# A change to a kernel

A Trainium2 kernel in Tile. Each change is traced through the code before it is run; then its result is given, and at the end why.

## The inputs

From the reference program:

~~~python
D_MODEL = 1024
BATCH = 1
SEQ = 1024
DEPTH = 2
DEC_BATCH = 8
DEC_SEQ = 4
PAST_LEN = 1024
PAGE_SIZE = 128
R_HEADS = 8
R_HEAD_DIM = 64
R_WIDTH = R_HEADS * R_HEAD_DIM
DECAY_LORA = 64
ICLR_LORA = 64
GATE_LORA = 128
SHIFT_W = 3 * R_WIDTH + DECAY_LORA + ICLR_LORA + GATE_LORA
A_HEADS = 8
KV_HEADS = 2
HEAD_DIM = 64
Q_WIDTH = A_HEADS * HEAD_DIM
KV_WIDTH = KV_HEADS * HEAD_DIM
GROUP = A_HEADS // KV_HEADS
WINDOW = 128
BLOCK = 128
ROPE_THETA = 10000.0
ATTN_SCALE = HEAD_DIM ** -0.5
IN_W = SHIFT_W + Q_WIDTH + 2 * KV_WIDTH + 2 * D_MODEL
D_FF = 4 * D_MODEL
ALPHA = (2 * DEPTH) ** 0.25
BETA = (8 * DEPTH) ** -0.25
LN_EPS = 1e-5
GN_EPS = 64e-5
kernel_name = 'rwkv7_swa_sink_gated_hybrid_step'
_drawn_inputs = setup_inputs
def setup_inputs(seed: int = 0) -> dict:
    key = jax.random.key(seed)
    ks = iter(jax.random.split(key, 32))
    f32 = jnp.float32
    nrm = lambda shape, s: jax.random.normal(next(ks), shape, f32) * s
    L = DEPTH
    wbuf = min(WINDOW, PAST_LEN)
    return {
        'x_prompt': nrm((BATCH, SEQ, D_MODEL), 1.0),
        'x_sample': nrm((DEC_BATCH, DEC_SEQ, D_MODEL), 1.0),
        'state_wkv': nrm((L, DEC_BATCH, R_HEADS, R_HEAD_DIM, R_HEAD_DIM), 0.5),
        'state_shift': nrm((L, DEC_BATCH, SHIFT_W), 1.0),
        'cache_k_win': nrm((L, DEC_BATCH, wbuf, KV_HEADS, HEAD_DIM), 1.0),
        'cache_v_win': nrm((L, DEC_BATCH, wbuf, KV_HEADS, HEAD_DIM), 1.0),
        'w_in': nrm((L, D_MODEL, IN_W), D_MODEL ** -0.5),
        'mu_shift': jax.random.uniform(next(ks), (L, SHIFT_W), f32),
        'decay_base': jax.random.uniform(next(ks), (L, R_WIDTH), f32, -6.0, -1.0),
        'decay_up': nrm((L, DECAY_LORA, R_WIDTH), 0.5 * DECAY_LORA ** -0.5),
        'iclr_base': nrm((L, R_WIDTH), 0.1),
        'iclr_up': nrm((L, ICLR_LORA, R_WIDTH), 0.5 * ICLR_LORA ** -0.5),
        'gate_up': nrm((L, GATE_LORA, R_WIDTH), GATE_LORA ** -0.5),
        'k_k': 0.85 + nrm((L, R_WIDTH), 0.05),
        'k_a': 1.0 + nrm((L, R_WIDTH), 0.05),
        'r_k': nrm((L, R_HEADS, R_HEAD_DIM), 0.1),
        'lnx_g': 1.0 + nrm((L, R_WIDTH), 0.05),
        'lnx_b': nrm((L, R_WIDTH), 0.02),
        'sinks': nrm((L, A_HEADS), 0.5),
        'w_br_rwkv': nrm((L, R_WIDTH, D_MODEL), BETA * R_WIDTH ** -0.5),
        'w_br_attn': nrm((L, Q_WIDTH, D_MODEL), BETA * Q_WIDTH ** -0.5),
        'w_out': nrm((L, D_MODEL, D_MODEL), BETA * D_MODEL ** -0.5),
        'ln1_g': 1.0 + nrm((L, D_MODEL), 0.05),
        'ln1_b': nrm((L, D_MODEL), 0.02),
        'w_ff_up': nrm((L, D_MODEL, D_FF), D_MODEL ** -0.5),
        'w_ff_down': nrm((L, D_FF, D_MODEL), BETA * D_FF ** -0.5),
        'ln2_g': 1.0 + nrm((L, D_MODEL), 0.05),
        'ln2_b': nrm((L, D_MODEL), 0.02),
    }
def setup_inputs(seed=0):
    import zlib
    import numpy as np
    out = dict(_drawn_inputs(seed))
    spreads = {}
    factors = {'r_k': 3.251, 'lnx_g': 8.0, 'lnx_b': 34.963, 'sinks': 189.93, 'w_br_attn': 2.927}
    for name, (base, spread) in spreads.items():
        noise = np.random.default_rng([zlib.crc32(name.encode()), seed]).standard_normal(out[name].shape)
        drawn = base * np.exp(spread * noise) if base else spread * noise
        out[name] = __import__('jax').numpy.asarray(drawn.astype(out[name].dtype))
    for name, factor in factors.items():
        out[name] = (out[name] * factor).astype(out[name].dtype)
    return out
~~~

## The kernel

This version passes the check below. Parts that the changes do not touch are left out, as marked.

~~~python
import math
from collections import deque
from contextlib import ExitStack
import numpy as np
import concourse.bass as bass
import concourse.tile as tile
from concourse import mybir
F32 = mybir.dt.float32
F32R = mybir.dt.float32r
I32 = mybir.dt.int32
AF = mybir.ActivationFunctionType
ALU = mybir.AluOpType
AX = mybir.AxisListType
L = 2
DM = 1024
TP = 1024
NB, NS = 8, 4
T = TP + NB * NS
KD = DM // 128
CH = [(0, 384), (384, 384), (768, 288)]
# ... lines 21 to 27 left out
Z_WA, Z_GD = 0, 1
Z_K, Z_R, Z_V = 2, 6, 10
Z_Q, Z_AK, Z_AV = 14, 18, 19
Z_GR, Z_GA = 20, 28
P_MU, P_KK, P_KA, P_RK, P_IB = 0, 14, 18, 22, 26
P_L1G, P_L1B, P_L2G, P_L2B = 30, 38, 46, 54
P_SINK, P_SINKS, P_DB, P_N = 62, 70, 71, 75
class Slots:
    def __init__(self, pool, name, n, nm):
        self.pool, self.name, self.nm = pool, name, nm
        self.free = [deque(range(n)) for _ in CH]
    def get(self, c, dtype=F32):
        j = self.free[c].popleft()
        tag = f"{self.name}{c}_{j}"
        t = self.pool.tile([128, CH[c][1]], dtype, tag=tag, name=self.nm(tag))
        return Slot(t, self, c, j)
class Slot:
# ... lines 45 to 49 left out
    def put(self):
        self.pool.free[self.c].append(self.j)
class Step:
    def __init__(self, l, pr, ci):
        self.l, self.pr, self.ci = l, pr, ci
        self.c0, self.n = CH[ci]
        self.np_ = min(self.n, TP - self.c0)
        self.nb = self.np_ // 128
        self.smp = self.np_ < self.n
class Kern:
    def __init__(self, tc, i, o, ctx):
        self.tc, self.nc, self.i, self.o = tc, tc.nc, i, o
        nc = tc.nc
# ... lines 63 to 69 stand in the diff
        self.pv = pool("psv", 1, space=bass.MemoryType.PSUM)
        self.pc = pool("psc", 3, space=bass.MemoryType.PSUM)
        self.dr = pool("dram", 1, space=bass.MemoryType.DRAM)
        self.n = 0
        def const(name, shape):
            t = self.cp.tile(list(shape), F32, tag=name, name=name)
            nc.sync.dma_start(out=t, in_=i[name])
            return t
        self.ident = const("ident", (128, 128))
        self.ones = const("ones", (128, 128))
        self.hsel = const("hsel", (128, 32))
# ... lines 81 to 105 stand in the diff
        return w
    def gemm(self, w, k0, rhs, n):
        nc = self.nc
        p = self.ps(self.mm, "mm")
        nk = len(rhs)
        for k in range(nk):
            hi, lo = rhs[k]
            wh, wl = w[:, 0, k0 + k, :], w[:, 1, k0 + k, :]
            for j, (a, b) in enumerate(((wh, hi), (wh, lo), (wl, hi))):
                nc.tensor.matmul(p[:, :n], lhsT=a, rhs=b[:, :n], start=(k == 0 and j == 0),
                                 stop=(k == nk - 1 and j == 2))
        return p
    def split(self, src, hi, lo):
        self.nc.scalar.copy(hi, src)
        self.nc.vector.tensor_tensor(lo, src, hi.bitcast(F32), op=ALU.subtract)
    def xr(self, c):
        return [(self.x[k][c][0].t, self.x[k][c][1].t) for k in range(KD)]
    def newton(self, pool, v, shape):
        nc = self.nc
        y = pool.tile(list(shape), F32, tag="nwy", name=self.nm("nwy"))
        u = pool.tile(list(shape), F32, tag="nwu", name=self.nm("nwu"))
        nc.vector.tensor_scalar(y.bitcast(I32), v.bitcast(I32), -0.5, MAGIC, op0=ALU.mult, op1=ALU.add)
        for _ in range(3):
            nc.vector.tensor_tensor(u, y, y, op=ALU.mult)
            nc.vector.scalar_tensor_tensor(u, u, -0.5, v, op0=ALU.mult, op1=ALU.mult)
            nc.vector.scalar_tensor_tensor(y, u, 1.5, y, op0=ALU.add, op1=ALU.mult)
        return y
    def layer_norm(self, tmp, small, acc, c, gcol, bcol, out=None):
        nc, par = self.nc, self.par
        c0, n = CH[c]
# ... lines 136 to 153 left out
        pv = self.ps(self.pg, "g")
# ... lines 155 to 168 left out
        pr = self.ps(self.pg, "g")
        for bi, (b, m) in enumerate(blks):
            nc.tensor.matmul(pr[:, b:b + m], lhsT=rb[0:m, bi, :], rhs=self.ident[0:m, 0:m], start=True, stop=True)
        for k in range(KD):
# ... lines 173 to 175 left out
            if out is None:
                hi, lo = self.outer.get(c, F32R), self.outer.get(c, F32R)
# ... lines 178 to 185 left out
    def attention(self, l):
        nc, tc, i, o = self.nc, self.tc, self.i, self.o
        with ExitStack() as ctx:
            ap = ctx.enter_context(tc.tile_pool(name=f"att{l}", bufs=1))
            ap2 = ctx.enter_context(tc.tile_pool(name=f"att2{l}", bufs=2))
# ... lines 191 to 206 left out
            def rope(zt, dst, scale):
                w = self.wload(i["w_in"][l, zt])
                raw = ap2.tile([128, T], F32, tag="qraw", name=self.nm("qraw"))
# ... lines 210 to 301 left out
            for g in range(2):
                sc = self.ps(self.pg, "g")
# ... lines 304 to 308 left out
                nc.tensor.matmul(sc[:, 128:160], lhsT=qs[:, 4 * g:4 * g + 4].rearrange("p e a c d -> p (e a c d)"),
                                 rhs=kf[:, TP:T], start=True, stop=True)
                p = softmax([sc[:, 0:160]], amask_s[:, g, :], self.par[:, P_SINKS:P_SINKS + 1], 160, 1)
                pt = self.ps(self.pg, "g")
                nc.tensor.transpose(pt[:, 0:128], p[:, 0, 0:128], self.ident)
                nc.tensor.transpose(pt[0:32, 128:256], p[:, 0, 128:160], self.ident)
                pT = ap3.tile([128, 512], F32, tag="pT", name=self.nm("pT"))
                nc.scalar.copy(pT[:, 0:128], pt[:, 0:128])
                nc.scalar.copy(pT[0:32, 128:256], pt[0:32, 128:256])
                for kv in range(2):
                    r = slice(64 * kv, 64 * kv + 64)
# ... lines 320 to 323 left out
                        b = 4 * g + b4
                        nc.tensor.matmul(po[r, b * 16:b * 16 + 16], lhsT=vc[:, b, r],
                                         rhs=pT[:, 32 * b4 + 16 * kv:32 * b4 + 16 * kv + 16],
                                         start=False, stop=(b4 == 3))
            ys = ap.tile([128, 4, 32], F32, tag="ys", name=self.nm("ys"))
# ... lines 329 to 334 stand in the diff
        for ci, (c0, n) in enumerate(CH):
            p = self.gemm(w, 0, self.xr(ci), n)
# ... lines 337 to 342 stand in the diff
            self.b1 = b1 = ctx.enter_context(tc.tile_pool(name=f"rw{l}", bufs=1))
            self.b2 = b2 = ctx.enter_context(tc.tile_pool(name=f"rw2{l}", bufs=2))
            self.b3 = ctx.enter_context(tc.tile_pool(name=f"rw3{l}", bufs=3))
            self.rd = ctx.enter_context(tc.tile_pool(name=f"rwd{l}", bufs=2, space=bass.MemoryType.DRAM))
# ... lines 347 to 404 stand in the diff
                    self.step_inv(steps[j + 1])
                if st.smp:
                    self.step_sample(st)
                self.step_post(st)
                if j + 2 < 12:
                    prep(j + 2)
                if st.ci == 2:
# ... lines 412 to 419 stand in the diff
        nc = self.nc
        c0, n = CH[ci]
        np_ = min(n, TP - c0)
        mu = self.par[:, P_MU + zt:P_MU + zt + 1]
        cz, shout = self.cz, self.shout
        nc.scalar.activation(out=out[:, :n], in_=p[:, :n], func=AF.Copy, scale=self.omu[:, zt:zt + 1])
        prev = self.zero1 if ci == 0 else cz[:, zt, ci - 1:ci]
        nc.vector.scalar_tensor_tensor(out[:, 1:np_], p[:, 0:np_ - 1], mu, out[:, 1:np_], op0=ALU.mult, op1=ALU.add)
        nc.vector.scalar_tensor_tensor(out[:, 0:1], prev, mu, out[:, 0:1], op0=ALU.mult, op1=ALU.add)
        last = cz[:, zt, ci:ci + 1] if ci < 2 else shout[:, zt, 0:1]
        nc.scalar.copy(last, p[:, np_ - 1:np_])
        if np_ < n:
            bt = lambda a: a[:, np_:n].rearrange("p (b t) -> p b t", b=8)
            nc.vector.scalar_tensor_tensor(bt(out)[:, :, 1:4], bt(p)[:, :, 0:3], mu, bt(out)[:, :, 1:4],
                                           op0=ALU.mult, op1=ALU.add)
            nc.vector.scalar_tensor_tensor(bt(out)[:, :, 0], self.ssh[:, zt, :], mu, bt(out)[:, :, 0],
                                           op0=ALU.mult, op1=ALU.add)
            nc.scalar.copy(shout[:, zt, 1:9], bt(p)[:, :, 3])
    def step_prep(self, st):
# ... lines 439 to 448 stand in the diff
        pl = t1("sg")
        nc.scalar.activation(out=pl[:, :n], in_=pw[:, :n], func=AF.Sigmoid, bias=pcol(P_DB))
        nc.vector.tensor_tensor_scan(pl[:, :np_], self.smask[:, :np_], pl[:, :np_], 0.0, op0=ALU.mult, op1=ALU.add)
        if smp:
            nc.vector.tensor_tensor_scan(pl[:, np_:n], self.smask[:, 384:416], pl[:, np_:n], 0.0,
                                         op0=ALU.mult, op1=ALU.add)
        pa = g()
        nc.tensor.matmul(pa[:, :n], lhsT=self.lup[64:128, fcol], rhs=self.la[64:128, c0:c0 + n], start=True, stop=True)
        a = t1("a")
        nc.scalar.activation(out=a[:, :n], in_=pa[:, :n], func=AF.Sigmoid, bias=pcol(P_IB))
        nch = np_ // 64
        eL = t1("eL", (128, 390), b3)
        st.eLp = eLp = eL[:, :nch * 65].rearrange("p (c t) -> p c t", t=65)
# ... lines 462 to 468 left out
                                 func=AF.Exp, scale=-C_DECAY)
        enL = t1("enL")
        nc.scalar.activation(out=enL[:, :n], in_=pl[:, :n], func=AF.Exp, scale=C_DECAY)
        rkk = st.rkk = t1("rkk", (128, 3, 256), b3)
        bk = t1("bk", (128, 3, 256))
# ... lines 474 to 482 stand in the diff
        nc.scalar.activation(out=sq[:, :n], in_=zk[:, :n], func=AF.Square, scale=pcol(P_KK))
        pn = g()
        for b in range(3):
            nc.tensor.matmul(pn[:, b * 32:b * 32 + 32], lhsT=sq[:, b * 128:b * 128 + 128], rhs=self.hsel,
# ... lines 487 to 489 left out
        rs = self.newton(b1, v.rearrange("p a b -> p (a b)"), (128, 6))
        rb = t1("sq")
        nc.vector.tensor_copy(rb.rearrange("p (b c) -> p b c", c=64), rs.unsqueeze(2).to_broadcast([128, 6, 64]))
        pb = g()
        for b in range(nb):
# ... lines 495 to 499 left out
        nc.vector.scalar_tensor_tensor(kk[:, :n], zk[:, :n], pcol(P_KK), pb[:, :n], op0=ALU.mult, op1=ALU.mult)
        mid = lambda t: t[:, 0:nb, 64:192].rearrange("p b (e c) -> p b e c", e=2)
        outer = lambda t: t[:, 0:nb, :].rearrange("p b (f c) -> p b f c", f=4)[:, :, 0:4:3, :]
        ch = lambda t: t[:, :np_].rearrange("p (b e c) -> p b e c", b=nb, e=2)
# ... lines 504 to 510 left out
        nc.scalar.activation(out=a[:, :n], in_=a[:, :n], func=AF.Identity, scale=pcol(P_KA), bias=self.oka[:, pr:pr + 1])
        km = a
        nc.vector.tensor_tensor(km[:, :n], zk[:, :n], a[:, :n], op=ALU.mult)
        nc.vector.tensor_tensor(mid(bk), ch(bb), ch(enL), op=ALU.mult)
        nc.vector.tensor_tensor(outer(bk), ch(km), ch(enL), op=ALU.mult)
# ... lines 516 to 524 stand in the diff
        pd = t1("sq")
        if smp:
            nc.gpsimd.memset(pd[:, n:384], 0.0)
        nc.vector.scalar_tensor_tensor(pd[:, :n], zr[:, :n], pcol(P_RK), km[:, :n], op0=ALU.mult, op1=ALU.mult)
        pn = g()
        for b in range(3):
            nc.tensor.matmul(pn[:, b * 32:b * 32 + 32], lhsT=pd[:, b * 128:b * 128 + 128], rhs=self.hsel,
                             start=True, stop=True)
# ... lines 533 to 539 stand in the diff
                pa = g()
# ... lines 541 to 551 stand in the diff
        vt = st.vt = t1("vt", (128, 3, 128), b3)
        nc.scalar.copy(vt[:, 0:nb, :].rearrange("p b c -> p (b c)"), pt[:, :np_])
        if smp:
            nc.gpsimd.memset(vt[:, 2, :], 0.0)
            pt = g()
            nc.tensor.transpose(pt[0:32, 0:128], zv[:, np_:n], self.ident)
            nc.scalar.copy(vt[0:32, 2, :], pt[0:32, 0:128])
        bkt = st.bkt = t1("bkt", (128, 3, 256), b2)
        for b in range(nb):
            pt = g()
            for e in range(2):
# ... lines 563 to 631 stand in the diff
        yt = st.yt = t1("yt", (128, 3, 128), b2)
        if st.smp:
            nc.gpsimd.memset(yt[:, 2, :], 0.0)
        cc = lambda: self.ps(self.pc, "c")
        hs = lambda h: slice(64 * h, 64 * h + 64)
        for b in range(nb):
            for e in range(2):
                Pb = 64 if e == 0 else 0
                B, K = slice(Pb, Pb + 64), slice(64 - Pb, 128 - Pb)
                S0, S1 = S[e], S[1 - e]
                es = slice(e * 128, e * 128 + 128)
                sav = t1("sav", (128, 128), b3)
                nc.gpsimd.tensor_copy(sav[K, :], vt[K, b, :])
                ecol = eLp[:, 2 * b + e, 64:65]
                sd = t1("sd", (128, 128), b2)
                nc.gpsimd.tensor_scalar(sd, S0, ecol, None, op0=ALU.mult)
# ... lines 648 to 665 stand in the diff
                nc.scalar.copy(yt[K, b, :], stt[K, 0:128])
    def step_post(self, st):
        nc, t1, b1, b2 = self.nc, self.t1, self.b1, self.b2
        yt, vt, lnx, nb, n, np_ = st.yt, st.vt, st.lnx, st.nb, st.n, st.np_
        gg = t1("gg")
        nc.sync.dma_start(out=gg[:, :n], in_=self.d_gg[st.l][st.pr, :, st.c0:st.c0 + n])
# ... lines 672 to 674 left out
        nc.vector.tensor_reduce(out=mu, in_=y6, op=ALU.add, axis=AX.X)
        nc.vector.tensor_scalar(mu, mu, 1.0 / 64, None, op0=ALU.mult)
        b6 = lambda t: t.unsqueeze(2).to_broadcast([128, 6, 64])
# ... lines 678 to 681 left out
        nc.vector.tensor_reduce(out=va, in_=sq.rearrange("p (g c) -> p g c", c=64), op=ALU.add, axis=AX.X)
        nc.vector.tensor_scalar(va, va, 1.0 / 64, GN_EPS, op0=ALU.mult, op1=ALU.add)
        rs = self.newton(b1, va, (128, 6))
        nc.vector.tensor_tensor(y6, y6, b6(rs), op=ALU.mult)
        lb = lambda j: lnx[:, j, :].unsqueeze(1).to_broadcast([128, 3, 128])
        nc.vector.tensor_tensor(yt, yt, lb(0), op=ALU.mult)
        nc.vector.tensor_tensor(yt, yt, lb(1), op=ALU.add)
        bo = t1("gsq")
        nc.gpsimd.tensor_tensor(bo.rearrange("p (g c) -> p g c", c=64), vt.rearrange("p b (h c) -> p (b h) c", h=2),
                                b6(st.rk), op=ALU.mult)
        nc.vector.tensor_tensor(yf, yf, bo, op=ALU.add)
# ... lines 693 to 699 left out
    def step_sample(self, st):
        nc, i, o, t1, b1, b2 = self.nc, self.i, self.o, self.t1, self.b1, self.b2
        l, pr, rkks, bks, vt, yt, eLs = st.l, st.pr, st.rkks, st.bks, st.vt, st.yt, st.eLs
        cc = lambda: self.ps(self.pc, "c")
        vv = lambda: self.ps(self.pv, "v")
        hs = lambda h: slice(64 * h, 64 * h + 64)
        K, B = slice(0, 32), slice(32, 64)
        Ss = t1("Ss", (128, 8, 128))
# ... lines 708 to 711 left out
        for h in range(2):
            pa = cc()
# ... lines 714 to 734 left out
        stt = cc()
# ... lines 736 to 739 left out
        rn = t1("rn", (128, 128), b2)
        nc.vector.tensor_scalar(rn[B, :], stt[B, 0:128], -1.0, None, op0=ALU.mult)
        sa = cc()
        for h in range(2):
            nc.tensor.matmul(sa[B, hs(h)], lhsT=Xs[B, h, :], rhs=rn[B, hs(h)], start=True, stop=True)
        sav = t1("savs", (64, 128))
# ... lines 746 to 756 left out
        for q in range(2):
# ... lines 758 to 763 left out
            pv = pS.rearrange("p (b c) -> p b c", b=4)
# ... lines 765 to 769 left out
    def mix(self, l, inner, small):
        nc, i = self.nc, self.i
        xf = [[inner.get(c) for c in range(3)] for _ in range(KD)]
        for k in range(KD):
            for c in range(3):
                hi, lo = self.x[k][c]
                nc.vector.tensor_tensor(xf[k][c].f, hi.f, lo.f, op=ALU.add)
        def load(src, pool):
            y = [[None] * 3 for _ in range(4)]
            for k in range(4):
                for c, (c0, n) in enumerate(CH):
                    raw, hi, lo = inner.get(c), pool.get(c, F32R), pool.get(c, F32R)
                    nc.sync.dma_start(out=raw.f, in_=src[k, :, c0:c0 + n])
                    self.split(raw.f, hi.t, lo.t)
                    raw.put()
                    y[k][c] = (hi, lo)
            return y
# ... lines 787 to 824 left out
        ws = [self.wload(i["w_out"][l, m]) for m in range(5, 8)]
# ... lines 826 to 832 left out
    def ff(self, l, inner, small):
# ... lines 834 to 836 left out
        def up(w, h, f, c):
            n = CH[c][1]
            p = self.gemm(w, 0, self.xr(c), n)
            z, hi, lo = inner.get(c), inner.get(c, F32R), inner.get(c, F32R)
# ... lines 841 to 844 left out
            h[f, c] = (hi, lo)
        def down(w, h, m, c, gi):
            n = CH[c][1]
            p = self.gemm(w, (m % 2) * 4, [(h[f, c][0].t, h[f, c][1].t) for f in range(G)], n)
            a = acc[m][c].f
            if gi == 0:
                hi, lo = self.x[m][c]
                nc.vector.scalar_tensor_tensor(a, hi.f, ALPHA, p[:, :n], op0=ALU.mult, op1=ALU.add)
                nc.vector.scalar_tensor_tensor(a, lo.f, ALPHA, a, op0=ALU.mult, op1=ALU.add)
            else:
                nc.vector.tensor_tensor(a, a, p[:, :n], op=ALU.add)
        for gi in range(ng):
            h = {}
            if gi == 0:
                ws = [self.wload(i["w_up"][l, f]) for f in range(3)]
                for c in range(3):
                    for f in range(3):
                        up(ws[f], h, f, c)
            for f in range(3 if gi == 0 else 0, G):
                w = self.wload(i["w_up"][l, gi * G + f])
                for c in range(3):
                    up(w, h, f, c)
            last = gi == ng - 1
            if last:
                for r in self.x:
                    for a, b in r:
# ... lines 871 to 877 stand in the diff
                    for c in range(3):
                        down(w, h, m, c, gi)
            for c in range(3):
                if last:
                    for m in range(KD):
                        down(ws[m // 2], h, m, c, gi)
# ... lines 884 to 886 left out
                if last:
                    self.layer_norm(inner, small, [acc[k][c] for k in range(KD)], c, P_L2G, P_L2B,
                                    out=self.o["y"] if l == L - 1 else None)
    def run(self):
        nc, tc, i = self.nc, self.tc, self.i
        self.x = [[None] * 3 for _ in range(KD)]
        for c, (c0, n) in enumerate(CH):
            for k in range(KD):
                raw = self.rp.tile([128, 1024], F32, tag="raw", name=self.nm("raw"))
                nc.sync.dma_start(out=raw[:, :n], in_=i["x"][k, :, c0:c0 + n])
                self.x[k][c] = (self.outer.get(c, F32R), self.outer.get(c, F32R))
                self.split(raw[:, :n], self.x[k][c][0].t, self.x[k][c][1].t)
# ... lines 899 to 906 stand in the diff
                self.ff(l, inner, sp)
def build(tc, i, o):
    with ExitStack() as ctx:
        Kern(tc, i, o, ctx).run()
def constants():
    c = {}
    f = np.float32
    c["ident"] = np.eye(128, dtype=f)
    c["ones"] = np.full((128, 128), 1.0 / DM, f)
    hs = np.zeros((128, 32), f)
    hs[:64, 0] = 1
    hs[64:, 1] = 1
    c["hsel"] = hs
    s = np.concatenate([np.arange(384) % 64, np.arange(32) % 4])
    c["smask"] = np.broadcast_to((s != 0).astype(f), (128, 416))
    s = np.arange(64)
    le, lt = (s[:, None] <= s[None]).astype(f), (s[:, None] < s[None]).astype(f)
    gm = np.zeros((128, 2, 128), f)
    for e in range(2):
        Pb = 64 if e == 0 else 0
        Pk = 64 - Pb
        gm[:, e, Pk:Pk + 64] = np.concatenate([le, le])
        gm[Pk:Pk + 64, e, Pb:Pb + 64] = lt
        gm[Pb:Pb + 64, e, Pb:Pb + 64] = -lt
    c["gmask"] = gm.reshape(128, 256)
    s = np.arange(32)
    same = s[:, None] // 4 == s[None] // 4
# ... lines 934 to 945 stand in the diff
    am = np.full((4, 2, 4, 4, 2, 160), NEG, f)
    for b4 in range(4):
        for t in range(4):
            for g in range(2):
# ... lines 950 to 952 left out
    c["amask_s"] = am.reshape(128, 2, 160)
    pos = np.concatenate([np.arange(TP), np.tile(1024 + np.arange(NS), NB)]).astype(f)
    half = 32
    inv = (np.float64(10000.0) ** (-(np.arange(half).astype(f) / f(half)).astype(np.float64))).astype(f)
    ang = (pos[None, :] * inv[:, None]).astype(f)
    co, si = np.cos(ang.astype(np.float64)).astype(f), np.sin(ang.astype(np.float64)).astype(f)
    c["cos"] = np.tile(co, (4, 1))
    c["sin"] = np.concatenate([-si, si, -si, si], 0)
    return {k: np.ascontiguousarray(v) for k, v in c.items()}
def layout(v):
    v = {k: np.asarray(a) for k, a in v.items()}
    d = constants()
    x = np.concatenate([v["x_prompt"][0], v["x_sample"].reshape(NB * NS, DM)], 0)
    d["x"] = x.T.reshape(KD, 128, T)
    cols = [np.arange(1536, 1792)]
    for base in (512, 0, 1024):
        cols += [np.arange(base, base + 512)]
    qh = lambda h: np.arange(1792 + 64 * h, 1792 + 64 * h + 64)
# ... lines 971 to 974 left out
    tiles = lambda w, m: w.reshape(L, -1, 128, m, 128).transpose(0, 3, 2, 1, 4)
    d["w_in"] = tiles(v["w_in"][:, :, cols], 36).reshape(L, 36, 128, 1024)
# ... lines 977 to 985 left out
    par = np.zeros((L, 128, P_N), np.float32)
# ... lines 987 to 1003 left out
    lnx = np.stack([v["lnx_g"].reshape(L, 4, 128), v["lnx_b"].reshape(L, 4, 128)], 2)
# ... lines 1005 to 1016 left out
def unlayout(r, zc):
    y = r["y"].reshape(DM, T).T
    pw = r["p_wkv"].reshape(L, 1, 8, 64, 64).transpose(0, 1, 2, 4, 3)
# ... lines 1020 to 1026 left out
    return tuple(np.ascontiguousarray(a) for a in outs)
# ... lines 1028 to 1039 left out
~~~

## The check

Each version is built for the chip and then run in the instruction-level simulator with its race detector on. The run must end, and the outputs must be finite and agree with the reference within bounds. A version can fail by a data race, a semaphore race, a deadlock, NaN or inf, wrong values, a read of memory that it has not written, or a refusal by the build. The simulator fills memory that was never written with NaN and refuses most reads of bytes that still belong to an earlier tile. Tile gives a tile its slot at its first write; tiles of one tag take their slots in the order in which the code first writes them, while other ready work may be reordered; a deadlock over slots is found when the kernel is built. The race detector takes semaphore waits and drains, with what follows from them, as order. Queue order serves between TensorE's matmuls and transposes, except in the row-tile case below; on another engine it does not order a compute instruction's write after an earlier compute instruction's read, whatever the distance. It also counts as data races, when nothing orders them, two engines on one PSUM bank and 32-partition quadrant, reads included; two matmuls from different row tiles of one tiling mode into one bank and quadrant; and two Pool instructions in which different Q7 cores both read or both write the same 16 partitions, the cores being counted from each operand's start partition. A wait on an engine's compute instruction covers its earlier compute instructions. Most reads of SBUF or PSUM bytes last written under another tensor's name are refused, padding included.

## Change 1, to the kernel above

~~~diff
--- before.py
+++ after.py
@@ -63,7 +63,7 @@
         pool = lambda name, bufs, **k: ctx.enter_context(tc.tile_pool(name=name, bufs=bufs, **k))
         self.cp = pool("const", 1)
         self.xp = pool("xpool", 1)
-        self.wp = pool("wpool", 4)
+        self.wp = pool("wpool", 3)
         self.rp = pool("rawpool", 2)
         self.mm = pool("psmm", 2, space=bass.MemoryType.PSUM)
         self.pg = pool("psg", 2, space=bass.MemoryType.PSUM)
@@ -81,25 +81,35 @@
         self.smask = const("smask", (128, 416))
         self.gmask = const("gmask", (128, 256))
         self.gmask_s = const("gmask_s", (64, 64))
+        self.xinit = {nb: const(f"xinit{nb}", (32 * nb, 8, 16)) for nb in (2, 3)}
+        self.m16 = const("m16", (128, 32))
         self.bmask2 = const("bmask2", (64, 8))
         self.zero1 = self.cp.tile([128, 1], F32, tag="zero1", name="zero1")
         nc.vector.memset(self.zero1, 0.0)
         self.outer = Slots(self.xp, "x", 2 * KD, self.nm)
+        z = self.rp.tile([128, 1024], F32, tag="raw", name="zz")
+        nc.vector.memset(z, 0.0)
+        self.scX = []
+        for k in range(2):
+            t = self.dr.tile([6, 4, 33, 32], F32, tag=f"scX{k}", name=f"scX{k}")
+            nc.sync.dma_start(out=t.rearrange("g h s t -> (g h s t)").rearrange("(p f) -> p f", p=128), in_=z[:, 0:198])
+            self.scX.append(t)
         dt = lambda name, shape: self.dr.tile(list(shape), F32, tag=name, name=name)
         self.d_ya = [dt(f"d_ya{l}", (4, 128, T)) for l in range(L)]
         self.d_yr = [dt(f"d_yr{l}", (4, 128, T)) for l in range(L)]
         self.d_gg = [dt(f"d_gg{l}", (4, 128, T)) for l in range(L)]
+        self.d_z = [dt(f"d_z{l}", (14, 128, T)) for l in range(L)]
         self.d_g = [dt(f"d_g{l}", (16, 128, T)) for l in range(L)]
     def nm(self, s):
         self.n += 1
         return f"{s}_{self.n}"
     def ps(self, pool, tag):
         return pool.tile([128, 512], F32, tag=tag, name=self.nm(tag))
-    def wload(self, src):
+    def wload(self, src, pool=None):
         nc = self.nc
         raw = self.rp.tile([128, 1024], F32, tag="raw", name=self.nm("raw"))
         nc.sync.dma_start(out=raw, in_=src)
-        w = self.wp.tile([128, 2, 8, 128], F32R, tag="w", name=self.nm("w"))
+        w = (pool or self.wp).tile([128, 2, 8, 128], F32R, tag="w", name=self.nm("w"))
         wf = w.rearrange("p a k c -> p a (k c)")
         nc.scalar.copy(wf[:, 0, :], raw)
         nc.vector.tensor_tensor(wf[:, 1, :], raw, wf[:, 0, :].bitcast(F32), op=ALU.subtract)
@@ -329,6 +339,8 @@
             nc.vector.tensor_copy(ys.rearrange("p i (b t) -> p i b t", b=8),
                                   po[:, 0:128].rearrange("p (b i t) -> p i b t", b=8, i=4))
             nc.sync.dma_start(out=self.d_ya[l][:, :, TP:T].rearrange("i p t -> p i t"), in_=ys)
+            for z in (Z_WA, Z_K, Z_R, Z_V, Z_GD):
+                self.project(l, z)
     def gate(self, l, m, pool):
         nc = self.nc
         w = self.wload(self.i["w_in"][l, Z_GR + m])
@@ -337,6 +349,29 @@
             s = pool.tile([128, 384], F32, tag="gs", name=self.nm("gs"))
             nc.scalar.activation(out=s[:, :n], in_=p[:, :n], func=AF.Sigmoid)
             nc.sync.dma_start(out=self.d_g[l][m, :, c0:c0 + n], in_=s[:, :n])
+    def layer_consts(self, l, ctx):
+        nc, tc, i, par = self.nc, self.tc, self.i, self.par
+        self.lp = ctx.enter_context(tc.tile_pool(name=f"lay{l}", bufs=1))
+        t1 = lambda *a, **k: self.t1(*a, pool=self.lp, **k)
+        self.ssh = t1("ssh", (128, 14, 8))
+        nc.sync.dma_start(out=self.ssh, in_=i["shift_fm"][l])
+        self.shout = t1("shout", (128, 14, 9))
+        self.cz = t1("cz", (128, 14, 2))
+        self.omu = t1("omu", (128, 14))
+        nc.vector.tensor_scalar(self.omu, par[:, P_MU:P_MU + 14], -1.0, 1.0, op0=ALU.mult, op1=ALU.add)
+        self.la = t1("la", (128, T))
+    def project(self, l, zt):
+        nc = self.nc
+        w = self.wload(self.i["w_in"][l, zt])
+        for ci, (c0, n) in enumerate(CH):
+            p = self.gemm(w, 0, self.xr(ci), n)
+            z = self.t1("z", pool=self.lp, bufs=2)
+            self.shift(p, zt, ci, z)
+            if zt == Z_WA:
+                nc.scalar.activation(out=self.la[0:64, c0:c0 + n], in_=z[0:64, :n], func=AF.Tanh)
+                nc.gpsimd.tensor_copy(self.la[64:128, c0:c0 + n], z[64:128, :n])
+            else:
+                nc.sync.dma_start(out=self.d_z[l][zt, :, c0:c0 + n], in_=z[:, :n])
     def rwkv(self, l):
         nc, tc, i, o, par = self.nc, self.tc, self.i, self.o, self.par
         with ExitStack() as ctx:
@@ -347,58 +382,32 @@
             t1 = self.t1
             self.lup = t1("lup", (128, 512))
             nc.sync.dma_start(out=self.lup, in_=i["lora_up"][l])
-            self.ssh = t1("ssh", (128, 14, 8))
-            nc.sync.dma_start(out=self.ssh, in_=i["shift_fm"][l])
-            self.shout = t1("shout", (128, 14, 9))
-            self.cz = t1("cz", (128, 14, 2))
-            self.omu = t1("omu", (128, 14))
-            nc.vector.tensor_scalar(self.omu, par[:, P_MU:P_MU + 14], -1.0, 1.0, op0=ALU.mult, op1=ALU.add)
             self.oka = t1("oka", (128, 4))
             nc.vector.tensor_scalar(self.oka, par[:, P_KA:P_KA + 4], -1.0, 1.0, op0=ALU.mult, op1=ALU.add)
-            self.la = t1("la", (128, T))
-            gup = t1("Nt", (128, 1024))
-            nc.sync.dma_start(out=gup[:, 0:512], in_=i["gate_up"][l])
-            wa, wg = self.wload(i["w_in"][l, Z_WA]), self.wload(i["w_in"][l, Z_GD])
-            for ci, (c0, n) in enumerate(CH):
-                p = self.gemm(wa, 0, self.xr(ci), n)
-                z = t1("z", pool=b2)
-                self.shift(p, Z_WA, ci, z)
-                nc.scalar.activation(out=self.la[0:64, c0:c0 + n], in_=z[0:64, :n], func=AF.Tanh)
-                nc.gpsimd.tensor_copy(self.la[64:128, c0:c0 + n], z[64:128, :n])
-            for ci, (c0, n) in enumerate(CH):
-                p = self.gemm(wg, 0, self.xr(ci), n)
-                z = t1("z", pool=b2)
-                self.shift(p, Z_GD, ci, z)
-                nc.scalar.activation(out=z[:, :n], in_=z[:, :n], func=AF.Sigmoid)
-                for pr in range(4):
-                    pG = self.ps(self.pg, "g")
-                    nc.tensor.matmul(pG[:, :n], lhsT=gup[:, pr * 128:pr * 128 + 128], rhs=z[:, :n], start=True, stop=True)
-                    gg = t1("gg")
-                    nc.scalar.copy(gg[:, :n], pG[:, :n])
-                    nc.sync.dma_start(out=self.d_gg[l][pr, :, c0:c0 + n], in_=gg[:, :n])
-            gates = list(range(16))
+            jobs = [lambda z=z: self.project(l, z) for p in range(1, 4) for z in (Z_K + p, Z_R + p, Z_V + p)]
+            jobs += [lambda m=m: self.gate(l, m, b1) for m in range(16)]
             steps = [Step(l, pr, ci) for pr in range(4) for ci in range(3)]
             pw = {}
             def prep(j):
                 st = steps[j]
                 if st.pr not in pw:
-                    ws = [self.wload(i["w_in"][l, z + st.pr]) for z in (Z_K, Z_R, Z_V)]
                     lnx = t1("lnx", (128, 2, 128), b2)
                     nc.sync.dma_start(out=lnx, in_=i["lnx"][l, st.pr])
-                    S = [t1("S", (128, 128), self.b2, bufs=4) for _ in range(2)]
+                    S = [t1("S", (128, 128), b2, bufs=4) for _ in range(2)]
                     for s in S:
                         nc.gpsimd.memset(s, 0.0)
-                    pw[st.pr] = (ws, lnx, S)
-                st.w, st.lnx, st.S = pw[st.pr]
+                    pw[st.pr] = (lnx, S)
+                st.lnx, st.S = pw[st.pr]
                 self.step_prep(st)
-            def gate(k=1):
+            def more(k):
                 for _ in range(k):
-                    if gates:
-                        self.gate(l, gates.pop(0), b1)
+                    if jobs:
+                        jobs.pop(0)()
             prep(0)
             self.step_inv(steps[0])
             prep(1)
-            gate(2)
+            self.gate_low_rank(l)
+            more(2)
             for j, st in enumerate(steps):
                 self.step_chain(st)
                 if j + 1 < 12:
@@ -412,8 +421,22 @@
                     for h in range(2):
                         r = slice(64 * h, 64 * h + 64)
                         nc.sync.dma_start(out=o["p_wkv"][l, st.pr, r, :], in_=st.S[0][r, r])
-                gate(1 if j < 10 else 2)
+                more(2)
             nc.sync.dma_start(out=o["shift"][l], in_=self.shout)
+    def gate_low_rank(self, l):
+        nc, t1 = self.nc, self.t1
+        gup = t1("Ss", (128, 1024))
+        nc.sync.dma_start(out=gup[:, 0:512], in_=self.i["gate_up"][l])
+        for ci, (c0, n) in enumerate(CH):
+            z = t1("zk", pool=self.b2)
+            nc.sync.dma_start(out=z[:, :n], in_=self.d_z[l][Z_GD, :, c0:c0 + n])
+            nc.scalar.activation(out=z[:, :n], in_=z[:, :n], func=AF.Sigmoid)
+            for pr in range(4):
+                pG = self.ps(self.pg, "g")
+                nc.tensor.matmul(pG[:, :n], lhsT=gup[:, pr * 128:pr * 128 + 128], rhs=z[:, :n], start=True, stop=True)
+                gg = t1("gg")
+                nc.scalar.copy(gg[:, :n], pG[:, :n])
+                nc.sync.dma_start(out=self.d_gg[l][pr, :, c0:c0 + n], in_=gg[:, :n])
     def t1(self, tag, shape=(128, 384), pool=None, **k):
         return (pool or self.b1).tile(list(shape), F32, tag=tag, name=self.nm(tag), **k)
     def shift(self, p, zt, ci, out):
@@ -439,10 +462,12 @@
         nc, par, t1, b1, b2, b3 = self.nc, self.par, self.t1, self.b1, self.b2, self.b3
         pr, ci = st.pr, st.ci
         c0, n, np_, nb, smp = st.c0, st.n, st.np_, st.nb, st.smp
-        wk, wr, wv = st.w
+        def load(tag, zt):
+            z = t1(tag, pool=b1 if zt == Z_V else b2)
+            nc.sync.dma_start(out=z[:, :n], in_=self.d_z[st.l][zt + pr, :, c0:c0 + n])
+            return z
         fcol = slice(128 * pr, 128 * pr + 128)
         pcol = lambda c: par[:, c + pr:c + pr + 1]
-        xr = self.xr(ci)
         g = lambda: self.ps(self.pg, "g")
         pw = g()
         nc.tensor.matmul(pw[:, :n], lhsT=self.lup[0:64, fcol], rhs=self.la[0:64, c0:c0 + n], start=True, stop=True)
@@ -474,9 +499,7 @@
         if smp:
             rkks = st.rkks = t1("rkks", (128, 64))
             bks = st.bks = t1("bks", (128, 64))
-        p = self.gemm(wk, 0, xr, n)
-        zk = t1("z", pool=b2)
-        self.shift(p, Z_K + pr, ci, zk)
+        zk = load("zk", Z_K)
         sq = t1("sq")
         if smp:
             nc.gpsimd.memset(sq[:, n:384], 0.0)
@@ -516,9 +539,7 @@
         if smp:
             nc.vector.tensor_tensor(bks[:, 32:64], bb[:, np_:n], enL[:, np_:n], op=ALU.mult)
             nc.vector.tensor_tensor(bks[:, 0:32], km[:, np_:n], enL[:, np_:n], op=ALU.mult)
-        p = self.gemm(wr, 0, xr, n)
-        zr = t1("z", pool=b2)
-        self.shift(p, Z_R + pr, ci, zr)
+        zr = load("zr", Z_R)
         nc.vector.tensor_tensor(outer(rkk), ch(zr), e4[:, :, :, 1:65], op=ALU.mult)
         if smp:
             nc.vector.tensor_tensor(bt(rkks, 0), bt(zr, np_), eLs[:, :, 1:5], op=ALU.mult)
@@ -533,7 +554,7 @@
         st.rk = t1("stok", (128, 6), b3)
         nc.vector.tensor_copy(st.rk.rearrange("p (b h) -> p b h", h=2),
                               pn[:, 0:96].rearrange("p (b c) -> p b c", c=32)[:, :, 0:2])
-        A = st.A = t1("A", (128, 3, 4, 128), b3)
+        A = st.A = t1("A", (128, 2, 3, 2, 128), b3)
         for b in range(nb):
             for h in range(2):
                 r = slice(64 * h, 64 * h + 64)
@@ -541,11 +562,9 @@
                 for e in range(2):
                     nc.tensor.matmul(pa[:, e * 128:e * 128 + 128], lhsT=bk[r, b, e * 128:e * 128 + 128],
                                      rhs=rkk[r, b, e * 128:e * 128 + 128], start=True, stop=True)
-                nc.vector.tensor_tensor(A[:, b, h::2, :], pa[:, 0:256].rearrange("p (e c) -> p e c", e=2),
+                nc.vector.tensor_tensor(A[:, :, b, h, :], pa[:, 0:256].rearrange("p (e c) -> p e c", e=2),
                                         self.gmask.rearrange("p (e c) -> p e c", e=2), op=ALU.mult)
-        p = self.gemm(wv, 0, xr, n)
-        zv = t1("z", pool=b2)
-        self.shift(p, Z_V + pr, ci, zv)
+        zv = load("zv", Z_V)
         pt = g()
         for b in range(nb):
             nc.tensor.transpose(pt[:, b * 128:b * 128 + 128], zv[:, b * 128:b * 128 + 128], self.ident)
@@ -563,69 +582,85 @@
                 nc.tensor.transpose(pt[:, e * 128:e * 128 + 128], bk[:, b, e * 128:e * 128 + 128], self.ident)
             nc.scalar.copy(bkt[:, b, :], pt[:, 0:256])
     def step_inv(self, st):
-        nc, i, t1 = self.nc, self.i, self.t1
+        nc, t1, b2 = self.nc, self.t1, self.b2
         nb, A = st.nb, st.A
-        R = nb * 8
-        scN = self.rd.tile([24, 32, 32], F32, tag="scN", name=self.nm("scN"))
-        scX = self.rd.tile([24, 32, 32], F32, tag="scX", name=self.nm("scX"))
-        blk = lambda e, q: (slice((64 if e == 0 else 0) + 32 * q, (64 if e == 0 else 0) + 32 * q + 32),
-                            slice((e * 2 + q) * nb * 2, (e * 2 + q + 1) * nb * 2))
+        bh = nb * 2
+        R = bh * 8
+        scN = self.rd.tile([6, 2, 65, 64], F32, tag="scN", name=self.nm("scN"))
+        scX = self.scX[st.ci % 2]
+        half = lambda e: 1 - e
+        hp = lambda e: slice(64 * half(e), 64 * half(e) + 64)
+        for e in range(2):
+            nc.sync.dma_start(out=scN[0:bh, half(e), 0:64].rearrange("g s t -> s g t"),
+                              in_=A[hp(e), e, 0:nb, :, hp(e)].rearrange("p b h t -> p (b h) t"))
+        Nm = t1("Nm", (128, 6, 32))
         for e in range(2):
             for q in range(2):
-                ps_, rw = blk(e, q)
-                for h in range(2):
-                    nc.sync.dma_start(out=scN[rw].rearrange("(b h) s t -> s b h t", h=2)[:, :, h, :],
-                                      in_=A[ps_, 0:nb, 2 * e + h, ps_])
-        Nt = t1("Nt", (128, 1024))
-        Xt = t1("Xt", (128, 8, 32))
-        pd2 = t1("pd2", (128, 8, 32))
-        nc.sync.dma_start(out=Xt[0:4 * R], in_=i["xinit24" if R == 24 else "xinit16"])
-        for gq in range(4):
-            nc.sync.dma_start(out=Nt[gq * R:(gq + 1) * R, :], in_=scN[0:R].rearrange("r s t -> r (s t)"))
-        nc.vector.memset(Nt[0:4 * R, 0:1024:33], 1.0)
-        N3 = Nt.rearrange("p (s t) -> p s t", s=32)
-        for k in range(1, 32):
-            m = k // 4 + 1
-            nc.vector.tensor_tensor(pd2[0:4 * R, 0:m, 0:k + 1], Xt[0:4 * R, 0:m, 0:k + 1],
-                                    N3[0:4 * R, 0:k + 1, k].unsqueeze(1).to_broadcast([4 * R, m, k + 1]), op=ALU.mult)
-            nc.vector.tensor_reduce(out=Xt[0:4 * R, 0:m, k], in_=pd2[0:4 * R, 0:m, 0:k + 1], op=ALU.add, axis=AX.X)
-        for gq in range(4):
-            nc.sync.dma_start(out=scX[0:R].rearrange("r (c g) t -> g r c t", g=4)[gq], in_=Xt[gq * R:(gq + 1) * R])
-        T1 = t1("T1", (128, 3, 2, 32))
+                ps_ = slice(64 * half(e) + 32 * q, 64 * half(e) + 32 * q + 32)
+                nc.gpsimd.tensor_tensor(Nm[ps_, 0:bh], A[ps_, e, 0:nb, :, ps_].rearrange("p b h t -> p (b h) t"),
+                                        self.m16[ps_].unsqueeze(1).to_broadcast([32, bh, 32]), op=ALU.mult)
+        Nt = t1("Nt", (128, 256), b2)
+        Xt = t1("Xt", (128, 8, 16), b2)
+        pd = t1("pd2", (128, 8, 16), b2)
+        for gq in range(2):
+            src = bass.AP(tensor=scN.tensor, offset=scN.offset, ap=[[1040, R], [64, 16], [1, 16]])
+            nc.sync.dma_start(out=Nt[gq * R:(gq + 1) * R, :], in_=src)
+        nc.gpsimd.tensor_copy(Xt[0:2 * R], self.xinit[nb][0:2 * R])
+        nc.vector.memset(Nt[0:2 * R, 0:256:17], 1.0)
+        N3 = Nt.rearrange("p (s t) -> p s t", s=16)
+        for k in range(1, 16):
+            m = k // 2 + 1
+            nc.vector.tensor_tensor(pd[0:2 * R, 0:m, 0:k + 1], Xt[0:2 * R, 0:m, 0:k + 1],
+                                    N3[0:2 * R, 0:k + 1, k].unsqueeze(1).to_broadcast([2 * R, m, k + 1]), op=ALU.mult)
+            nc.vector.tensor_reduce(out=Xt[0:2 * R, 0:m, k], in_=pd[0:2 * R, 0:m, 0:k + 1], op=ALU.add, axis=AX.X)
+        for gq in range(2):
+            dst = bass.AP(tensor=scX.tensor, offset=scX.offset + 32 * gq,
+                          ap=[[528, R], [64, 8], [1, 16]])
+            nc.sync.dma_start(out=dst, in_=Xt[gq * R:(gq + 1) * R])
+        D = t1("D", (128, 6, 32))
+        for a in range(4):
+            nc.sync.dma_start(out=D[32 * a:32 * a + 32, 0:bh], in_=scX[0:bh, a, 0:32].rearrange("g s t -> s g t"))
+        DT = t1("DT", (128, 6, 32))
+        nc.vector.transpose(out=DT[:, 0:bh], in_=D[:, 0:bh])
+        pW = self.ps(self.pv, "v")
+        grp = [slice(32 * a, 32 * a + 32) for a in range(4)]
+        for j in range(bh):
+            for r in grp:
+                nc.tensor.matmul(pW[r, j * 32:j * 32 + 32], lhsT=Nm[r, j, :], rhs=DT[r, j, :], start=True, stop=True)
+        Wt = t1("Wt", (128, 6, 32))
+        nc.vector.tensor_copy(Wt[:, 0:bh].rearrange("p j c -> p (j c)"), pW[:, 0:bh * 32])
+        pX = self.ps(self.pv, "v")
+        for j in range(bh):
+            for r in grp:
+                nc.tensor.matmul(pX[r, j * 32:j * 32 + 32], lhsT=Wt[r, j, :], rhs=D[r, j, :], start=True, stop=True)
         for e in range(2):
             for q in range(2):
-                ps_, rw = blk(e, q)
-                for h in range(2):
-                    nc.sync.dma_start(out=A[ps_, 0:nb, 2 * e + h, ps_],
-                                      in_=scX[rw].rearrange("(b h) s t -> s b h t", h=2)[:, :, h, :])
-            ps_, _ = blk(e, 0)
-            for b in range(nb):
-                nc.vector.transpose(out=T1[ps_, b], in_=A[ps_, b, 2 * e:2 * e + 2, ps_])
+                r = grp[2 * half(e) + q]
+                nc.vector.tensor_tensor(A[r, e, 0:nb, :, r], D[r, 0:bh].rearrange("p (b h) t -> p b h t", h=2),
+                                        pX[r, 0:bh * 32].rearrange("p (b h t) -> p b h t", h=2, t=32), op=ALU.add)
+        T1 = t1("DT", (128, 6, 32))
+        for e in range(2):
+            r = grp[2 * half(e)]
+            nc.vector.transpose(out=T1[r, 0:bh], in_=A[r, e, 0:nb, :, r])
         pW = self.ps(self.pv, "v")
+        for j in range(bh):
+            for e in range(2):
+                lo, hi = grp[2 * half(e)], grp[2 * half(e) + 1]
+                nc.tensor.matmul(pW[hi, j * 32:j * 32 + 32], lhsT=A[lo, e, j // 2, j % 2, hi], rhs=T1[lo, j, :],
+                                 start=True, stop=True)
+        Wt = t1("Wt", (128, 6, 32))
         for e in range(2):
-            lo, _ = blk(e, 0)
-            hi, _ = blk(e, 1)
-            for b in range(nb):
-                for h in range(2):
-                    nc.tensor.matmul(pW[hi, (b * 2 + h) * 32:(b * 2 + h) * 32 + 32], lhsT=A[lo, b, 2 * e + h, hi],
-                                     rhs=T1[lo, b, h, :], start=True, stop=True)
-        Wt = t1("Wt", (128, 3, 2, 32))
+            hi = grp[2 * half(e) + 1]
+            nc.vector.tensor_copy(Wt[hi, 0:bh].rearrange("p j c -> p (j c)"), pW[hi, 0:bh * 32])
+        pX = self.ps(self.pv, "v")
+        for j in range(bh):
+            for e in range(2):
+                lo, hi = grp[2 * half(e)], grp[2 * half(e) + 1]
+                nc.tensor.matmul(pX[lo, j * 32:j * 32 + 32], lhsT=Wt[hi, j, :], rhs=A[hi, e, j // 2, j % 2, hi],
+                                 start=True, stop=True)
         for e in range(2):
-            hi, _ = blk(e, 1)
-            nc.vector.tensor_copy(Wt[hi, 0:nb].rearrange("p b h c -> p (b h c)"), pW[hi, 0:nb * 64])
-        pX = self.ps(self.pv, "v")
-        for e in range(2):
-            lo, _ = blk(e, 0)
-            hi, _ = blk(e, 1)
-            for b in range(nb):
-                for h in range(2):
-                    nc.tensor.matmul(pX[lo, (b * 2 + h) * 32:(b * 2 + h) * 32 + 32], lhsT=Wt[hi, b, h, :],
-                                     rhs=A[hi, b, 2 * e + h, hi], start=True, stop=True)
-        for e in range(2):
-            lo, _ = blk(e, 0)
-            hi, _ = blk(e, 1)
-            nc.vector.tensor_copy(A[lo, 0:nb, 2 * e:2 * e + 2, hi],
-                                  pX[lo, 0:nb * 64].rearrange("p (b h c) -> p b h c", b=nb, h=2))
+            lo, hi = grp[2 * half(e)], grp[2 * half(e) + 1]
+            nc.vector.tensor_copy(A[lo, e, 0:nb, :, hi], pX[lo, 0:bh * 32].rearrange("p (b h c) -> p b h c", h=2, c=32))
     def step_chain(self, st):
         nc, t1, b2, b3 = self.nc, self.t1, self.b2, self.b3
         A, vt, rkk, bkt, eLp, S, nb = st.A, st.vt, st.rkk, st.bkt, st.eLp, st.S, st.nb
@@ -648,18 +683,18 @@
                 stt = cc()
                 nc.tensor.matmul(stt[:, 0:128], lhsT=rkk[:, b, es], rhs=S0, start=True, stop=False)
                 for h in range(2):
-                    nc.tensor.matmul(stt[B, hs(h)], lhsT=A[K, b, 2 * e + h, B], rhs=vt[K, b, hs(h)],
+                    nc.tensor.matmul(stt[B, hs(h)], lhsT=A[K, e, b, h, B], rhs=vt[K, b, hs(h)],
                                      start=False, stop=(h == 1))
                 rn = t1("rn", (128, 128), b2)
                 nc.vector.tensor_scalar(rn[B, :], stt[B, 0:128], -1.0, None, op0=ALU.mult)
                 sa = cc()
                 for h in range(2):
-                    nc.tensor.matmul(sa[B, hs(h)], lhsT=A[B, b, 2 * e + h, B], rhs=rn[B, hs(h)], start=True, stop=True)
+                    nc.tensor.matmul(sa[B, hs(h)], lhsT=A[B, e, b, h, B], rhs=rn[B, hs(h)], start=True, stop=True)
                 nc.vector.tensor_copy(sav[B, :], sa[B, 0:128])
                 pS = cc()
                 nc.tensor.matmul(pS[:, 0:128], lhsT=bkt[:, b, es], rhs=sav, start=True, stop=True)
                 for h in range(2):
-                    nc.tensor.matmul(stt[K, hs(h)], lhsT=A[:, b, 2 * e + h, K], rhs=sav[:, hs(h)], start=False, stop=(h == 1))
+                    nc.tensor.matmul(stt[K, hs(h)], lhsT=A[:, e, b, h, K], rhs=sav[:, hs(h)], start=False, stop=(h == 1))
                 for h in range(2):
                     r = hs(h)
                     nc.vector.scalar_tensor_tensor(S1[r, r], pS[r, r], ecol[r, :], sd[r, r], op0=ALU.mult, op1=ALU.add)
@@ -871,7 +906,7 @@
                         a.put()
                         b.put()
                 self.x = [[None] * 3 for _ in range(KD)]
-                ws = [self.wload(i["w_down"][l, gi, mp]) for mp in range(4)]
+                ws = [self.wload(i["w_down"][l, gi, mp], small if mp == 3 else None) for mp in range(4)]
             for mp in range(0 if last else 4):
                 w = self.wload(i["w_down"][l, gi, mp])
                 for m in (2 * mp, 2 * mp + 1):
@@ -899,8 +934,10 @@
         for l in range(L):
             self.par = self.cp.tile([128, P_N], F32, tag=f"par{l}", name=f"par{l}")
             nc.sync.dma_start(out=self.par, in_=i["par"][l])
-            self.attention(l)
-            self.rwkv(l)
+            with ExitStack() as ctx:
+                self.layer_consts(l, ctx)
+                self.attention(l)
+                self.rwkv(l)
             with tc.tile_pool(name=f"in{l}", bufs=1) as ip, tc.tile_pool(name=f"sm{l}", bufs=1) as sp:
                 inner = Slots(ip, f"i{l}_", 20, self.nm)
                 self.mix(l, inner, sp)
@@ -934,12 +971,15 @@
     le, lt = (same & (s[:, None] <= s[None])).astype(f), (same & (s[:, None] < s[None])).astype(f)
     c["gmask_s"] = np.block([[le, lt], [le, -lt]])
     c["bmask2"] = ((np.arange(64)[:, None] % 32) // 4 == np.arange(8)[None]).astype(f)
-    for R in (24, 16):
-        x = np.zeros((4, R, 8, 32), f)
-        for g in range(4):
+    for nb in (2, 3):
+        x = np.zeros((2, 16 * nb, 8, 16), f)
+        for g in range(2):
             for cc in range(8):
-                x[g, :, cc, 4 * cc + g] = 1
-        c[f"xinit{R}"] = x.reshape(4 * R, 8, 32)
+                x[g, :, cc, 2 * cc + g] = 1
+        c[f"xinit{nb}"] = x.reshape(32 * nb, 8, 16)
+    m = np.zeros((4, 32, 32), f)
+    m[:, 0:16, 16:32] = 1
+    c["m16"] = m.reshape(128, 32)
     q, k = np.arange(128)[:, None], np.arange(256)[None]
     dist = q + 128 - k
     c["amask"] = np.where((dist >= 0) & (dist <= 128), 0.0, NEG).astype(f)
~~~

### Trace

1. Inventory, in diff order.
   - `wpool` 4 to 3 buffers.
   - New constants `xinit2`, `xinit3`, `m16`; DRAM tiles `scX0`, `scX1`, zeroed from `zz` of tag "raw"; DRAM `d_z`.
   - `wload` takes a pool. `attention` ends with five `project` calls.
   - `layer_consts` opens pool `lay{l}` with `ssh`, `shout`, `cz`, `omu`, `la`. `project` writes `z` (2 slots), then `la` or `d_z`.
   - `rwkv`: job list, no weights in `prep`; `gate_low_rank` reuses tags "Ss", "zk", "gg".
   - `step_prep`: `zk`, `zr`, `zv` come from DRAM; `A` becomes (128,2,3,2,128).
   - `step_inv`: 16-wide substitution, then two merges through tag "v".
   - `step_chain`: `A` re-indexed. `ff`: the fourth last-group weight comes from `small`. `run`: outer stack. `constants`: new arrays.

2. `scX` init. 6·4·33·32 = 25344 = 128·198, and `z[:, 0:198]` has been fully memset. Every byte of both tiles is therefore written under its own name before use, including the row of padding.

3. Job order: is `d_z` read before it is projected? Attention writes rows 0, 1, 2, 6, 10. The list then starts K1, R1, V1, K2, R2, V2, K3, R3, V3, then 16 gates.
   - `more(2)` before the loop does K1, R1; j=0 does V1, K2; `prep(3)` at j=1 needs K1, R1, V1, all issued.
   - j=1 does R2, V2; j=2 K3, R3; j=3 V3 and gate 0. `prep(6)` at j=4 and `prep(9)` at j=7 are covered.
   - 25 jobs against 2+24 calls, so every gate is written. `shout` gets all 14 rows before `o["shift"]`.
   - Writes and reads go through the same DRAM tile, so the generated waits cover them.

4. `shift` state. `self.ssh`, `cz`, `omu` belong to `lay{l}`, opened before attention and closed after rwkv. Each `project` runs ci 0, 1, 2, so `cz[:, zt, ci-1]` is written before it is read.

5. Slots. "zk" has two slots and its last reader is inside `step_prep`; the three `gate_low_rank` uses come after `prep(1)` and release at their matmuls. "Ss" holds `gup` (4096 bytes, equal to (8,128) fp32) and is released before the sample step. "zv" has one slot, finished at the transposes. No cycle appears. For `wpool`, one weight per `project` or `gate` is live; `mix` shows `range(5, 8)`, three; `ff` first group three; last group three plus one in `small`. Uses inside left-out lines cannot be counted.

6. `scN` addressing. A g holds 2·65·64 = 8320 elements, a half 4160 = 4·1040, and 1040 = 16·65 steps down a diagonal block. Row r = 8g+4·half+a. Its last element is 3120+15·64+15 = 4095 within the half, inside the 64 written rows, so padding row 64 is not read. R = 48 for nb=3 and 32 for nb=2; rows end at 47 → g=5, and 31 → g=3, matching bh = 6 and 4.
   - The source is (R,16,16) and the destination `Nt[..., :]` is (R,256): equal counts, 256 contiguous destination elements in the same order. Whether the builder wants equal dimension counts is not printed; the Trainium skill does not say.

7. The recursion. `0:256:17` sets the 16 diagonal elements. Partition gq·R+r, slot c is row 2c+gq; `xinit` puts 1 at column 2cc+g. At k=1, m=1: row 0 gets N01, row 1 gets 1. At k=8, m=5: row 8 keeps 1, row 9 sums zeros. At k=15, m=8: all rows. 2R is 96 or 64, the constants' 32·nb.

8. `scX` write. 528 = 16·32+16, the second diagonal block; 1056 = 33·32 is one a, 4224 one g. Row r = 8g+2a+sub matches step 6's order, since a = 2·half+(block//2). Offset 32·gq with step 64 gives row 2c+gq. Off-diagonal blocks stay zero, also for nb=2 reuse. The read `scX[0:bh, a, 0:32]` gives (32,bh,32), equal to `D`. Both names are the tile's own tensor, used again across steps, with accesses tracked per tensor.

9. First merge. `DT` is the block transpose of `D`. `pW` = Nmᵀ·Dᵀ = (D·Nm)ᵀ, copied to `Wt`; `pX` = D·Nm·D. `m16` keeps s in 0..15, t in 16..31, so D + `pX` is the 32-block inverse, the off-diagonal X1·N·X2.
   - Do matmuls from different row tiles meet in one bank and quadrant? `for r in grp` reads partitions r and writes `pW[r]`: row tile a meets only quadrant a. Each is a lone `start=True` group with no later accumulation, so clearing bits costs nothing. `pX` needs the one "v" slot, hence waits for the Vector copy of `pW`.

10. Second merge. e=0: lo 64:96, hi 96:128; e=1: 0:32 and 32:64. `pW[hi]` = (X11·N12)ᵀ from row tile lo only; `pX[lo]` = X11·N12·X22 from row tile hi only. One row tile per quadrant again, and the change of row tile between `pX` and `pW` has a Vector read between. The copies read only `hi` and then only `lo`, which were written. `T1` reads `A[r, e, 0:nb, :, r]`, strides 256 and 128, as 4-D against 3-D `T1[r, 0:bh]`; merged they are the same blocks in order. A shape check would be a builder matter, left open.

11. Pool neighbours. The four `Nm` instructions start at 64, 96, 0, 32 with `A`, `m16`, `Nm` all on the same start, on disjoint partitions; repeats in later steps use the same cores. `xinit` and `Xt` start at 0. Operands are all SBUF. `Nm` reads `A` before Vector overwrites it; that write-after-read crosses engines and gets a wait, as do the two `scN` DMAs reading `A`.

12. `A` layout. The product writes `A[:, :, b, h, :]` over e; `gmask` has the −lt block at 64 for e=0, which equals `hp(0)`. `step_chain` uses `A[K, e, b, h, B]`, `A[B, e, b, h, B]`, `A[:, e, b, h, K]`, the exact renaming of `b, 2*e+h`. The lower block of [B,B] keeps its masked zeros.

13. Space. In rwkv: `wpool` −8192; `Nt` −2048; "zk", "zr", "zv" +7680 while `z` moves; `D`, `DT`, `Nm` less `T1` +1536; constants +1152. Net is near zero. In `ff`, `small` +8192 against `wpool` −8192, plus 1152. The full total cannot be formed from the printed lines. PSUM stays 2+2+1+3 = 8 banks.

14. Weighing. No step found a fault. The riskiest new access is the hand-strided pair through `scN` and `scX`; 1040 = 16·65 and 528 = 16·33, with full initialisation by `in_=z[:, 0:198]`, close it. What remains is builder strictness over the unequal dimension counts, the `wpool` uses inside left-out lines and an unseen space total. The forecast is a pass.

Verdict before the run: it passes the check (chance of passing: 77 in 100).

### Result

The version passed the check.

## Why change 1 passed

A near version deadlocked:

~~~text
DeadlockException: Deadlock detected!
Tile w_3013_17845 (needed by I-17846, InstTensorCopy from kernel.py::114) is waiting for a slot of tag 'w' of pool 'wpool' (bufs=3); all of that tag's slots are held by w_3007_17830, w_3009_17835, w_3011_17840.
Tile raw_3155_18634 (needed by I-18635, InstDMACopy from kernel.py::111) is waiting for a slot of tag 'raw' of pool 'rawpool' (bufs=2); all of that tag's slots are held by raw_3012_17843, raw_3148_18542.
If the tiles on a line above must be live at the same time, raise bufs= for their tag or give some of them another tag.
  line 1075, in kernel: with tile.TileContext(nc) as tc:
~~~

From that version to this one (the hunks that bear on the fault; 4 others are left out):

~~~diff
--- before.py
+++ after.py
@@ -106,9 +106,9 @@
     def ps(self, pool, tag):
         return pool.tile([128, 512], F32, tag=tag, name=self.nm(tag))
-    def wload(self, src):
+    def wload(self, src, pool=None):
         nc = self.nc
         raw = self.rp.tile([128, 1024], F32, tag="raw", name=self.nm("raw"))
         nc.sync.dma_start(out=raw, in_=src)
-        w = self.wp.tile([128, 2, 8, 128], F32R, tag="w", name=self.nm("w"))
+        w = (pool or self.wp).tile([128, 2, 8, 128], F32R, tag="w", name=self.nm("w"))
         wf = w.rearrange("p a k c -> p a (k c)")
         nc.scalar.copy(wf[:, 0, :], raw)
@@ -906,5 +907,5 @@
                         b.put()
                 self.x = [[None] * 3 for _ in range(KD)]
-                ws = [self.wload(i["w_down"][l, gi, mp]) for mp in range(4)]
+                ws = [self.wload(i["w_down"][l, gi, mp], small if mp == 3 else None) for mp in range(4)]
             for mp in range(0 if last else 4):
                 w = self.wload(i["w_down"][l, gi, mp])
~~~

The tightest place is the last group of `ff`. `self.wp = pool("wpool", 3)` leaves three weight slots, yet four `w_down` weights must be live together. The code makes all four before the loop `for c in range(3)`, whose inner loop calls `down(ws[m // 2], h, m, c, gi)` for eight values of m. So `ws[3]` is needed at c=0 (m=6, 7), before `ws[0]` is used again at c=1 and last at c=2.

The near version took all four from `wpool`. Its message fits: a fourth `w` waits while `w_3007`, `w_3009` and `w_3011` hold the three slots, and none can be released before the fourth has been used. `raw_3012`, held in the second line, is likely the staging tile of that fourth weight; the message does not name the pair.

Here `small if mp == 3 else None` and `(pool or self.wp).tile(` give the fourth weight its own slot in the `sm{l}` pool, so three remain for `wpool`. The kernel before the change was protected by four buffers. The deciding rule, that a tile waits until a slot of its tag is free, comes from the message and the check's text.

On a chip. No chip run of this version is shown, and a pass in the simulator leaves that open.

The trace in hindsight. Step 5 decided it: "last group three plus one in `small`" is the count the near version broke, though the c-outer order that keeps all four alive was not traced.

Step 3 is false in "Attention writes rows 0, 1, 2, 6, 10": of `d_z` it writes 1, 2, 6 and 10, as `Z_WA` (0) goes to `self.la`. The order argument stands, since no `d_z` row 0 is read.

The pass settles, for the build and simulator, the unequal dimension counts (steps 6 and 10), the unseen `wpool` uses (step 5) and the space total (step 13). Step 13 did not add the `lay{l}` pool, now open during attention. Steps 5 and 13 left unseen lines open.

To carry over. When a change lowers the buffers of a weight pool, count the tiles of that tag that must be live at once, especially a list of weights made before a loop that uses all of them on every trip.
